# A change to a kernel

A Trainium2 kernel in Tile. Each change is traced through the code before it is run; then its result is given, and at the end why.

## The inputs

From the reference program:

~~~python
D_MODEL = 1024
BATCH = 1
SEQ = 512
DEPTH = 2
N_Q_HEADS = 8
N_KV_HEADS = 2
HEAD_DIM = 64
Q_GROUP = N_Q_HEADS // N_KV_HEADS
WINDOW = 128
BLOCK = 128
ROPE_THETA = 500000.0
ROT_DIM = HEAD_DIM // 4
ATTN_WIDTH = N_Q_HEADS * HEAD_DIM
KV_WIDTH = N_KV_HEADS * HEAD_DIM
NEG_INF = -1e30
CONV_WIDTH = D_MODEL // 2
CONV_K = 3
SSM_WIDTH = D_MODEL // 2
SSM_GROUP = 16
SSM_GROUPS = SSM_WIDTH // SSM_GROUP
SSM_STATE = 64
DT_MIN = 1e-3
DT_MAX = 1e-1
N_BRANCH = 3
GATE_WIDTH = N_BRANCH * D_MODEL
FFN_HIDDEN = -(-8 * D_MODEL // (3 * 256)) * 256
NORM_EPS = 1e-6
IN_SIZES = (ATTN_WIDTH, KV_WIDTH, KV_WIDTH, CONV_WIDTH, CONV_WIDTH, CONV_WIDTH, SSM_WIDTH, GATE_WIDTH)
IN_COLS = sum(IN_SIZES)
IN_SPLITS = tuple(int(v) for v in np.cumsum(IN_SIZES)[:-1])
kernel_name = "hybrid_gated_swa_conv_s5_block"
~~~

The reference program's inputs, by name, type and shape:

~~~text
x: float32 [1, 512, 1024]
norm_mix: float32 [2, 1024]
w_in: float32 [2, 1024, 5888]
b_gate: float32 [2, 3072]
attn_sinks: float32 [2, 8]
w_attn_o: float32 [2, 512, 1024]
conv_w: float32 [2, 3, 512]
w_conv_o: float32 [2, 512, 1024]
ssm_a_re: float32 [2, 32, 64]
ssm_a_im: float32 [2, 32, 64]
ssm_b_re: float32 [2, 32, 64, 16]
ssm_b_im: float32 [2, 32, 64, 16]
ssm_c_re: float32 [2, 32, 16, 64]
ssm_c_im: float32 [2, 32, 16, 64]
ssm_d: float32 [2, 512]
ssm_log_dt: float32 [2, 32]
w_ssm_glu: float32 [2, 512, 512]
w_ssm_o: float32 [2, 512, 1024]
w_mix_o: float32 [2, 1024, 1024]
norm_ffn: float32 [2, 1024]
w_ffn_in: float32 [2, 1024, 5632]
w_ffn_out: float32 [2, 2816, 1024]
norm_final: float32 [1024]
~~~

## The kernel

This version passes the check below.

~~~python
from contextlib import ExitStack
import numpy as np
import concourse.bass as bass
import concourse.tile as tile
from concourse import mybir
from concourse._compat import with_exitstack
F32 = mybir.dt.float32
F32R = mybir.dt.float32r
I32 = mybir.dt.int32
AF = mybir.ActivationFunctionType
ALU = mybir.AluOpType
PSUM = bass.MemoryType.PSUM
P = 128
D = 1024
S = 512
DEPTH = 2
KT = D // P
NH = 8
NKV = 2
HD = 64
NB = S // P
ROT = 16
HALF = ROT // 2
THETA = 500000.0
CW = 512
GRP = 16
NSTATE = 64
TJ = 4
NCK = S // TJ
FFN = 2816
EPS = 1e-6
SSM_AT = [
    (1, 2, 13, 15, 18, 22, 31),
    (14, 15, 17, 19, 22, 26, 32),
    (18, 19, 22, 24, 27, 30, 33),
    (23, 24, 27, 29, 31, 34, 35),
]
TAB_AT = [(0, 3), (20, 21)]
ATT_AT, ATT_LAG = (0, 1, 3, 5, 7), 4
FGROUPS = [(0, 8), (8, 16), (16, 18), (18, 22)]
OFF_K, OFF_V, OFF_CB, OFF_CC, OFF_CX, OFF_U, OFF_G = 512, 640, 768, 1280, 1792, 2304, 2816
V_NM, V_NF, V_BG, V_CW, V_SD, V_SK, V_LEN = 0, 8, 16, 40, 52, 56, 64
V_FIN = DEPTH * V_LEN
V_ALL = V_FIN + 8
@with_exitstack
def hybrid_kernel(ctx, tc, xin, wst, vec, ssp, ssb, sbt, cst, out):
    nc = tc.nc
    V, A, T = nc.vector, nc.scalar, nc.tensor
    cp = ctx.enter_context(tc.tile_pool(name="cp", bufs=1))
    wp = ctx.enter_context(tc.tile_pool(name="wp", bufs=3))
    up = ctx.enter_context(tc.tile_pool(name="up", bufs=1))
    ap = ctx.enter_context(tc.tile_pool(name="ap", bufs=1))
    sp = ctx.enter_context(tc.tile_pool(name="sp", bufs=2))
    ps = ctx.enter_context(tc.tile_pool(name="ps", bufs=1, space=PSUM))
    dr = ctx.enter_context(tc.tile_pool(name="dr", bufs=1, space=bass.MemoryType.DRAM))
    NU2 = 61
    NWP, NRAW, AHEAD = 3, 2, 2
    def u2(shape, dt=F32, name="u2"):
        return up.tile(shape, dt, tag="u2", bufs=NU2, name=name)
    def mmps(shape, name):
        return ps.tile(shape, F32, tag="mm", bufs=4, name=name)
    def auxps(shape, name):
        return ps.tile(shape, F32, tag="aux", bufs=4, name=name)
    def small(shape, name, dt=F32, bufs=2):
        return sp.tile(shape, dt, tag=name, bufs=bufs, name=name)
    vecs = cp.tile([P, V_ALL], F32, name="vecs")
    csts = cp.tile([P, 4 * P + NB * ROT + 2 * GRP], F32, name="csts")
    mask = csts[:, 0 : 3 * P]
    ident = csts[:, 3 * P : 4 * P]
    rope = csts[:, 4 * P : 4 * P + NB * ROT].rearrange("p (n two e) -> p n two e", n=NB, two=2)
    same_h = csts[:, 4 * P + NB * ROT :].rearrange("p (g h) -> p g h", g=2)
    ones = cp.tile([P, P], F32, name="ones")
    nc.gpsimd.memset(ones, 1.0)
    A.activation(small([P, 1], "warm"), ones[:, 0:1], AF.Square)
    pwarm = mmps([P, P], "pwarm")
    for _ in range(9):
        T.matmul(pwarm, ones, ones, start=True, stop=True)
    sizes = []
    for l in range(DEPTH):
        sizes += [1024] * 22
        for b in range(3):
            sizes += [1024] * KT + [S] * 12 if b == 2 else [1024] * 2 + [S, 1024] * 6 + [S] * 2
        sizes += [1024] * KT
        for f0, f1 in FGROUPS:
            sizes += [1024] * (2 * (f1 - f0)) + [1024] * (f1 - f0)
    sizes.append(1024)
    ready = []
    loaded = [0]
    raws = []
    def fetch_chunk(queue=nc.sync, parts=1):
        i = loaded[0]
        loaded[0] += 1
        raw = wp.tile([P, 1024], F32, tag="raw", bufs=NRAW, name="raw")
        n = sizes[i] // parts
        cuts = [slice(j * n, (j + 1) * n) for j in range(parts)]
        for c in cuts:
            dma = queue.dma_start(raw[:, c], wst[i, :, c])
        raws.append((raw, cuts))
        return dma
    def chunk_steps():
        if not raws:
            fetch_chunk()
        raw, cuts = raws.pop(0)
        hi = wp.tile([P, 1024], F32R, tag="whi", bufs=NWP, name="whi")
        lo = wp.tile([P, 1024], F32R, tag="wlo", bufs=NWP, name="wlo")
        for c in cuts:
            A.copy(hi[:, c], raw[:, c])
            yield
            V.tensor_tensor(out=lo[:, c], in0=raw[:, c], in1=hi[:, c].bitcast(F32), op=ALU.subtract)
            yield
        ready.append((hi, lo))
    def load_chunk():
        for _ in chunk_steps():
            pass
    def chunk():
        while len(ready) <= AHEAD and (raws or loaded[0] < len(sizes)):
            load_chunk()
        return ready.pop(0)
    def mm3(o, w, x, start, stop):
        (wh, wl), (xh, xl) = w, x
        for i, (a, b) in enumerate(((wh, xh), (wh, xl), (wl, xh))):
            T.matmul(o, a, b, start=start and i == 0, stop=stop and i == 2)
    def gemm(o, w, kcols, xs):
        n = len(xs)
        for k in range(n):
            c = kcols(k)
            mm3(o, (w[0][:, c], w[1][:, c]), xs[k], k == 0, k == n - 1)
    def split(src, scale, shape=(P, S), hi=None, lo=None, on_v=False):
        if hi is None:
            hi, lo = u2(list(shape), F32R, "hi"), u2(list(shape), F32R, "lo")
        if scale is None:
            A.copy(hi, src)
            V.tensor_tensor(out=lo, in0=src, in1=hi.bitcast(F32), op=ALU.subtract)
        else:
            if on_v:
                V.tensor_scalar(out=hi, in0=src, scalar1=scale, scalar2=None, op0=ALU.mult)
            else:
                A.activation(hi, src, AF.Copy, scale=scale)
            V.scalar_tensor_tensor(
                out=lo, in0=src, scalar=scale, in1=hi.bitcast(F32), op0=ALU.mult, op1=ALU.subtract
            )
        return hi, lo
    def norm_accumulate(x, ssum, n=S):
        sq = u2([P, n], F32, "sq")
        A.activation(sq, x, AF.Square)
        if ssum is None:
            return sq
        V.tensor_tensor(out=ssum, in0=ssum, in1=sq, op=ALU.add)
        return ssum
    def norm_steps(ssum, got, n=NB, bank=auxps):
        pm = bank([P, n], "pm")
        parts = ssum if isinstance(ssum, list) else [ssum]
        for i in range(n):
            for j, part in enumerate(parts):
                T.matmul(
                    pm[:, i : i + 1], part[:, i * P : (i + 1) * P], ones[:, 0:1],
                    start=j == 0, stop=j == len(parts) - 1,
                )
        ms = small([P, n], "n_ms")
        V.tensor_scalar(out=ms, in0=pm, scalar1=1.0 / D, scalar2=EPS, op0=ALU.mult, op1=ALU.add)
        half = small([P, n], "n_half", I32)
        V.tensor_scalar(out=half, in0=ms.bitcast(I32), scalar1=1, scalar2=None, op0=ALU.logical_shift_right)
        y0 = small([P, n], "n_y0", I32)
        V.tensor_scalar(out=y0, in0=half, scalar1=-1.0, scalar2=float(0x5F3759DF), op0=ALU.mult, op1=ALU.add)
        hs = small([P, n], "n_hs")
        V.tensor_scalar(out=hs, in0=ms, scalar1=-0.5, scalar2=None, op0=ALU.mult)
        y = y0.bitcast(F32)
        for it in range(3):
            t = small([P, n], f"n_t{it}")
            V.tensor_tensor(out=t, in0=y, in1=y, op=ALU.mult)
            V.tensor_tensor(out=t, in0=t, in1=hs, op=ALU.mult)
            yn = small([P, n], f"n_y{it + 1}")
            V.scalar_tensor_tensor(out=yn, in0=t, scalar=1.5, in1=y, op0=ALU.add, op1=ALU.mult)
            y = yn
        yield
        pr = bank([P, n * P], "pr")
        for i in range(n):
            T.transpose(pr[:, i * P : (i + 1) * P], y[:, i : i + 1].to_broadcast([P, P]), ident)
        got += [y, pr]
        yield
    def broadcast_of(pr, want_r2=False):
        rb = ap.tile([P, S], F32, tag="rb", bufs=2, name="rb")
        A.copy(rb, pr)
        r2 = None
        if want_r2:
            r2 = ap.tile([P, S], F32, tag="r2", bufs=1, name="r2")
            V.tensor_tensor(out=r2, in0=rb, in1=rb, op=ALU.mult)
        return rb, r2
    def vcol(l, base, i):
        return vecs[:, l * V_LEN + base + i : l * V_LEN + base + i + 1]
    def ts(out, in0, s1, s2, o0, o1=None):
        if s2 is None:
            V.tensor_scalar(out=out, in0=in0, scalar1=s1, scalar2=None, op0=o0)
        else:
            V.tensor_scalar(out=out, in0=in0, scalar1=s1, scalar2=s2, op0=o0, op1=o1)
        return out
    def tt(out, a, b, op):
        V.tensor_tensor(out=out, in0=a, in1=b, op=op)
        return out
    def stt(out, a, s, b, o0, o1):
        V.scalar_tensor_tensor(out=out, in0=a, scalar=s, in1=b, op0=o0, op1=o1)
        return out
    KC = lambda k: slice(k * P, (k + 1) * P)
    PARTS = [(g2, j) for g2 in range(2) for j in range(TJ)]
    def rows_of_part(g2, j):
        return slice((g2 * TJ + j) * GRP, (g2 * TJ + j + 1) * GRP)
    xt = [u2([P, S], F32, "x") for _ in range(KT)]
    fetch_chunk(nc.scalar, 2)
    for k in range(KT):
        nc.sync.dma_start(xt[k], xin[:, k])
        if k == 0:
            nc.sync.dma_start(vecs, vec)
        if k == 3:
            fetch_chunk()
    xg = []
    first = chunk_steps()
    with tc.manual_schedule(engines={mybir.EngineType.DVE, mybir.EngineType.Activation}):
        for k in range(KT):
            if k == 4:
                load_chunk()
                third = fetch_chunk()
            if k < 2:
                next(first)
            xg.append(split(xt[k], vcol(0, V_NM, k), on_v=k < 4))
            if k < 2:
                next(first)
            if k == 1:
                next(first, None)
    with tc.issue_after(third.ins):
        nc.sync.dma_start(csts, cst)
    def u_products(ssum):
        pus, got = [auxps([P, S], "pu") for _ in range(4)], []
        norm = norm_steps(ssum, got, bank=mmps)
        for kk in range(4):
            w = chunk()
            for k2 in range(2):
                k = 2 * kk + k2
                for o in range(4):
                    c = slice(k2 * S + o * P, k2 * S + (o + 1) * P)
                    mm3(pus[o], (w[0][:, c], w[1][:, c]), xg[k], k == 0, k == KT - 1)
                if k == 5:
                    next(norm)
        return pus, norm, got
    def u_evacuated(pus, norm, got):
        next(norm)
        rb, r2 = broadcast_of(got[1], True)
        uts = []
        for o in range(4):
            u = u2([P, TJ, NCK], F32, "uperm")
            tt(
                u.rearrange("p j c -> p c j"), pus[o].rearrange("p (c j) -> p c j", j=TJ),
                rb.rearrange("p (c j) -> p c j", j=TJ), ALU.mult,
            )
            ut = u2([P, 4, NCK], F32, "ut")
            for g2, jr in PARTS:
                (nc.sync if o == 3 else nc.gpsimd).dma_start(ut[rows_of_part(g2, jr)], u[g2::2, TJ - 1 - jr])
            uts.append(ut)
        return uts, got[0], rb, r2
    def q_products(pq, ws, kks, ns):
        for kk in kks:
            for n in ns:
                for k in (2 * kk, 2 * kk + 1):
                    c = slice((k % 2) * S, (k % 2) * S + S)
                    mm3(
                        pq[n], [xg[k][i][:, n * P : (n + 1) * P] for i in range(2)],
                        [ws[kk][i][:, c] for i in range(2)], k == 0, k == KT - 1,
                    )
    def first_products(ssum):
        u = u_products(ssum)
        pq, ws = [mmps([P, S], "pqb") for _ in range(NB - 1)], [chunk()]
        q_products(pq, ws, [0], range(NB - 1))
        u = u_evacuated(*u)
        ws.append(chunk())
        q_products(pq, ws, [1], range(NB - 1))
        pq.append(mmps([P, S], "pqb"))
        q_products(pq, ws, [0, 1], [NB - 1])
        return u + ((pq, ws),)
    load_chunk()
    ssum = None
    for k in range(KT):
        ssum = norm_accumulate(xt[k], ssum)
    uts, rcol, rb, r2, qprod = first_products(ssum)
    NQ = 16
    LQ = DEPTH * NQ
    sspt = cp.tile([P, 3, LQ], F32, name="sspt")
    with tc.issue_after(third.ins):
        nc.sync.dma_start(sspt, ssp)
    hb = cp.tile([P, DEPTH, 24], F32, name="hb")
    sink8 = cp.tile([P, DEPTH, NH], F32, name="sink8")
    for l in range(DEPTH):
        ts(sink8[:, l], vecs[:, l * V_LEN + V_SK : l * V_LEN + V_SK + NH], 8.0, None, ALU.mult)
        ts(hb[:, l], vecs[:, l * V_LEN + V_BG : l * V_LEN + V_BG + 24], 0.5, None, ALU.mult)
    _n = [0]
    def tiny(dt=F32, shape=(P, LQ)):
        _n[0] += 1
        return cp.tile(list(shape), dt, name=f"ssm_c{_n[0]}")
    def tmp(dt=F32, shape=(P, LQ)):
        return sp.tile(list(shape), dt, tag="ssm_tmp", bufs=8, name="ssm_tmp")
    MAGIC = 12582912.0
    def round_of(x, factor):
        k = tmp()
        ts(k, x, factor, MAGIC, ALU.mult, ALU.add)
        k2 = tmp()
        ts(k2, k, MAGIC, None, ALU.subtract)
        return k2
    def exp_of(x0):
        x = ts(tmp(), x0, -87.0, 88.0, ALU.max, ALU.min)
        k = round_of(x, 1.4426950408889634)
        f = stt(tmp(), k, -0.693359375, x, ALU.mult, ALU.add)
        f = stt(tmp(), k, 2.12194440e-4, f, ALU.mult, ALU.add)
        p = ts(tmp(), f, 1.0 / 5040, None, ALU.mult)
        q = tmp()
        for c in (1.0 / 720, 1.0 / 120, 1.0 / 24, 1.0 / 6, 0.5, 1.0):
            stt(q, p, c, f, ALU.add, ALU.mult)
            p, q = q, p
        e = ts(q, k, 127.0, 8388608.0, ALU.add, ALU.mult)
        ei = sp.tile([P, LQ], I32, tag="ssm_ei", bufs=1, name="ssm_ei")
        V.tensor_copy(ei, e)
        o = tiny()
        stt(o, p, 1.0, ei.bitcast(F32), ALU.add, ALU.mult)
        return o
    def sincos_of(y):
        k = round_of(y, 1.0 / (2 * np.pi))
        c1 = 6.28125
        c2 = 0.0019350051879882812
        c3 = 2 * np.pi - c1 - c2
        r = stt(tmp(), k, -c1, y, ALU.mult, ALU.add)
        r = stt(tmp(), k, -c2, r, ALU.mult, ALU.add)
        r = stt(tmp(), k, -c3, r, ALU.mult, ALU.add)
        h = ts(tmp(), r, 0.5, None, ALU.mult)
        h2 = tt(tmp(), h, h, ALU.mult)
        fact = [1.0]
        for i in range(1, 15):
            fact.append(fact[-1] * i)
        def poly(n0):
            cs = [(-1) ** i / fact[2 * i + n0] for i in range(7)]
            p = ts(tmp(), h2, cs[6], None, ALU.mult)
            for i in range(5, 0, -1):
                p = stt(tmp(), p, cs[i], h2, ALU.add, ALU.mult)
            return p, cs[0]
        p, c0 = poly(1)
        s = stt(tiny(), p, c0, h, ALU.add, ALU.mult)
        p, c0 = poly(0)
        c = ts(tiny(), p, c0, None, ALU.add)
        return double_angle(c, s)
    def double_angle(c, s):
        s2 = stt(tiny(), s, 2.0, c, ALU.mult, ALU.mult)
        t = tt(tmp(), s, s, ALU.mult)
        c2 = ts(tiny(), t, -2.0, 1.0, ALU.mult, ALU.add)
        return c2, s2
    a_re, a_im, logdt = sspt[:, 0], sspt[:, 1], sspt[:, 2]
    dt = exp_of(logdt)
    er = exp_of(tt(tiny(), a_re, dt, ALU.mult))
    c1_, s1_ = sincos_of(tt(tiny(), a_im, dt, ALU.mult))
    pw = cp.tile([P, 2, TJ + 1, LQ], F32, name="pw")
    V.memset(pw[:, 0, 0], 1.0)
    V.memset(pw[:, 1, 0], 0.0)
    tt(pw[:, 0, 1], er, c1_, ALU.mult)
    tt(pw[:, 1, 1], er, s1_, ALU.mult)
    for lo_, hi_, by in ((2, 3, 1), (3, 5, 2)):
        n = hi_ - lo_
        dst = [pw[:, i, lo_:hi_] for i in range(2)]
        src = [pw[:, i, lo_ - by : hi_ - by] for i in range(2)]
        m = [pw[:, i, by : by + 1].to_broadcast([P, n, LQ]) for i in range(2)]
        t1 = sp.tile([P, 4, LQ], F32, tag="pw_t1", bufs=1, name="pw_t1")
        t2 = sp.tile([P, 4, LQ], F32, tag="pw_t2", bufs=1, name="pw_t2")
        tt(t1[:, :n], src[0], m[0], ALU.mult)
        tt(t2[:, :n], src[1], m[1], ALU.mult)
        tt(dst[0], t1[:, :n], t2[:, :n], ALU.subtract)
        tt(t1[:, :n], src[0], m[1], ALU.mult)
        tt(t2[:, :n], src[1], m[0], ALU.mult)
        tt(dst[1], t1[:, :n], t2[:, :n], ALU.add)
    den = tt(tmp(), a_re, a_re, ALU.mult)
    d2 = tt(tmp(), a_im, a_im, ALU.mult)
    den = tt(tmp(), den, d2, ALU.add)
    rden = tiny()
    V.reciprocal(rden, den)
    nre = ts(tiny(), pw[:, 0, 1], -1.0, None, ALU.add)
    nim = pw[:, 1, 1]
    f_re, f_im = tiny(), tiny()
    t = tt(tmp(), nre, a_re, ALU.mult)
    t2 = tt(tmp(), nim, a_im, ALU.mult)
    t = tt(tmp(), t, t2, ALU.add)
    tt(f_re, t, rden, ALU.mult)
    t = tt(tmp(), nim, a_re, ALU.mult)
    t2 = tt(tmp(), nre, a_im, ALU.mult)
    t = tt(tmp(), t, t2, ALU.subtract)
    tt(f_im, t, rden, ALU.mult)
    cph, sph = c1_, s1_
    r4 = er
    for _ in range(2):
        cph, sph = double_angle(cph, sph)
        r4 = tt(tiny(), r4, r4, ALU.mult)
    pf = cp.tile([P, 2, TJ, LQ], F32, name="pf")
    fb = [f.unsqueeze(1).to_broadcast([P, TJ, LQ]) for f in (f_re, f_im)]
    p1 = [pw[:, i, 1 : TJ + 1] for i in range(2)]
    t1 = sp.tile([P, TJ, LQ], F32, tag="pw_t1", bufs=1, name="pw_t1")
    t2 = sp.tile([P, TJ, LQ], F32, tag="pw_t2", bufs=1, name="pw_t2")
    tt(t1, p1[0], fb[0], ALU.mult)
    tt(t2, p1[1], fb[1], ALU.mult)
    tt(pf[:, 0], t1, t2, ALU.subtract)
    tt(t1, p1[0], fb[1], ALU.mult)
    tt(t2, p1[1], fb[0], ALU.mult)
    tt(pf[:, 1], t1, t2, ALU.add)
    pft = auxps([P, 2, P], "pft")
    for i in range(2):
        T.transpose(pft[:, i], pf[:, i].rearrange("p j q -> p (j q)"), ident)
    pfs = cp.tile([P, 2, P], F32, name="pfs")
    A.copy(pfs, pft)
    pfd = dr.tile([TJ, DEPTH, NQ, 2, 2, NSTATE], F32, name="pfd")
    nc.sync.dma_start(pfd.rearrange("j l q i g s -> (j l q) (i g s)"), pfs.rearrange("p i n -> p (i n)"))
    bd = cp.tile([P, 2, NQ, 2, GRP], F32, name="bd")
    nc.gpsimd.memset(bd, 0.0)
    kpad = cp.tile([P, 2, 2 * TJ - 1, GRP], F32, name="kpad")
    nc.gpsimd.memset(kpad, 0.0)
    def cplx(o_re, o_im, a, b, t1, t2):
        tt(t1, a[0], b[0], ALU.mult)
        tt(t2, a[1], b[1], ALU.mult)
        tt(o_re, t1, t2, ALU.subtract)
        tt(t1, a[0], b[1], ALU.mult)
        tt(t2, a[1], b[0], ALU.mult)
        tt(o_im, t1, t2, ALU.add)
    def cplx_apart(o, a, b, shape, neg_im=False):
        t = u2([P, 2] + shape[1:], F32, "apt")
        t1, t2 = t[:, 0], t[:, 1]
        for i in range(2):
            tt(t1, a[0], b[i], ALU.mult)
            tt(t2, a[1], b[1 - i], ALU.mult)
            for g2 in range(2):
                rows = slice(g2 * 64, g2 * 64 + 64)
                if i == 0:
                    tt(o[0][rows, :, g2], t1[rows], t2[rows], ALU.subtract)
                elif neg_im:
                    stt(o[1][rows, :, g2], t1[rows], -1.0, t2[rows], ALU.mult, ALU.subtract)
                else:
                    tt(o[1][rows, :, g2], t1[rows], t2[rows], ALU.add)
    def ssm_params(l, store):
        qs = slice(l * NQ, (l + 1) * NQ)
        b_c = cp.tile([P, 4, NQ, GRP], F32, tag="b_c", name="b_c")
        with tc.issue_after(third.ins):
            nc.sync.dma_start(b_c, ssb[:, l])
        fb = [f[:, qs].unsqueeze(2).to_broadcast([P, NQ, GRP]) for f in (f_re, f_im)]
        cplx_apart([bd[:, 0], bd[:, 1]], [b_c[:, 0], b_c[:, 1]], fb, [P, NQ, GRP])
        store.append(b_c)
    def ssm_tables(l, half, store):
        nq = NQ // 2
        qs = slice(l * NQ + half * nq, l * NQ + (half + 1) * nq)
        tab = cp.tile([P, 2, nq, NCK], F32, tag="tab", name="tab")
        store.append(tab)
        tc_, tn_ = tab[:, 0], tab[:, 1]
        V.memset(tc_[:, :, 0:1], 1.0)
        V.memset(tn_[:, :, 0:1], 0.0)
        c, s = cph[:, qs], sph[:, qs]
        n = 1
        while n < NCK:
            t1 = u2([P, nq, NCK // 2], F32, "tabt")[:, :, :n]
            t2 = u2([P, nq, NCK // 2], F32, "tabt")[:, :, :n]
            ang = [v.unsqueeze(2).to_broadcast([P, nq, n]) for v in (c, s)]
            cplx(tc_[:, :, n : 2 * n], tn_[:, :, n : 2 * n], [tc_[:, :, :n], tn_[:, :, :n]], ang, t1, t2)
            n *= 2
            if n < NCK:
                s2, c2, t = small([P, nq], "ph_s"), small([P, nq], "ph_c"), small([P, nq], "ph_t")
                stt(s2, s, 2.0, c, ALU.mult, ALU.mult)
                tt(t, s, s, ALU.mult)
                ts(c2, t, -2.0, 1.0, ALU.mult, ALU.add)
                c, s = c2, s2
            if n == NCK // 2:
                yield
        yield
    def ssm_octet(l, o, ut, store, yso):
        b_c = store[0]
        bt, pt = u2([P, 2, 4, NSTATE], F32, "bt"), u2([P, 4, 2, NSTATE], F32, "pt")
        nc.sync.dma_start(bt, sbt[:, l, :, 4 * o : 4 * o + 4])
        for g2, j in PARTS:
            nc.sync.dma_start(
                pt[rows_of_part(g2, j)],
                pfd[j, l, 4 * o : 4 * o + 4, :, g2].unsqueeze(0).to_broadcast([GRP, 4, 2, NSTATE]),
            )
        qs = slice(4 * o, 4 * o + 4)
        q0 = l * NQ + 4 * o
        shape = [P, 4, TJ, GRP]
        apart = [P, 4, 2, TJ, GRP]
        flat = lambda x, q: x[:, q].rearrange("p g j h -> p (g j h)")
        def powers(j0):
            return [
                pw[:, i, j0 : j0 + TJ, q0 : q0 + 4].rearrange("p j q -> p q j").unsqueeze(3).to_broadcast(shape)
                for i in range(2)
            ]
        cl = [u2(apart, F32, "cl") for _ in range(2)]
        vt = [u2([P, 4, 2, NSTATE], F32, "vt") for _ in range(2)]
        for t in cl + vt:
            nc.gpsimd.memset(t, 0.0)
        cplx_apart(
            cl, [b_c[:, 2 + i, qs].unsqueeze(2).to_broadcast(shape) for i in range(2)], powers(0), shape, neg_im=True
        )
        yield
        cplx_apart(vt, [bt[:, i] for i in range(2)], [pt[:, :, i] for i in range(2)], [P, 4, NSTATE])
        yield
        pk = auxps([P, 2, TJ, GRP], "pk")
        for i in range(2):
            for q in range(4):
                T.matmul(
                    pk.rearrange("p g j h -> p (g j h)")[32 * q : 32 * q + 32],
                    bd[:, i, 4 * o + q].rearrange("p g h -> p (g h)"), flat(cl[i], q), start=i == 0, stop=i == 1,
                )
        stt(kpad[:, :, TJ - 1], same_h, vcol(l, V_SD, o), pk[:, :, 0], ALU.mult, ALU.add)
        A.copy(kpad[:, :, TJ:], pk[:, :, 1:])
        kd = dr.tile([2, GRP, 4, 2, (2 * TJ - 1) * GRP], F32, tag="kd", bufs=2, name="kd")
        nc.gpsimd.dma_start(
            kd.rearrange("g h q e n -> q (g h) (e n)"), kpad.rearrange("p g j h -> p (g j h)")
        )
        mt = u2([P, 4, 2, TJ * GRP], F32, "mt")
        for g2, jr in PARTS:
            nc.gpsimd.dma_start(
                mt[rows_of_part(g2, jr)],
                kd[g2, :, :, :, jr * GRP : (jr + TJ) * GRP],
            )
        yield
        pv = [auxps([P, 4, NCK], "pvv") for _ in range(2)]
        for i in range(2):
            for q in range(4):
                T.matmul(pv[i][:, q], vt[i][:, q].rearrange("p g s -> p (g s)"), ut[:, q], start=True, stop=True)
        tab = store[1 + o // 2]
        qt = slice((o % 2) * 4, (o % 2) * 4 + 4)
        tcs = [tab[:, i, qt] for i in range(2)]
        s4 = lambda name: u2([P, 4, NCK], F32, name)
        rt, w, t1, t2 = s4("s_r"), s4("s_w"), s4("s_t"), s4("s_t")
        A.copy(rt, r4[:, q0 : q0 + 4].unsqueeze(2).to_broadcast([P, 4, NCK]))
        V.memset(rt[:, :, 0:1], 0.0)
        z = [s4("s_z"), s4("s_z")]
        f2 = lambda x: x.rearrange("p q c -> p (q c)")
        for i in range(2):
            tt(t1, pv[i], tcs[0], ALU.mult)
            tt(t2, pv[1 - i], tcs[1], ALU.mult)
            tt(w, t1, t2, ALU.subtract if i else ALU.add)
            V.tensor_tensor_scan(
                out=f2(z[i]), data0=f2(rt), data1=f2(w), initial=0.0, op0=ALU.mult, op1=ALU.add
            )
        xs = [s4("s_x"), s4("s_x")]
        cplx(xs[0], xs[1], z, tcs, t1, t2)
        yield
        py = auxps([P, 4, NCK], "py")
        yj = u2([P, 4, NCK], F32, "yj")
        for q in range(4):
            T.matmul(py[:, q], mt[:, q].rearrange("p g n -> p (g n)"), ut[:, q], start=True, stop=False)
            for i in range(2):
                T.matmul(
                    py[:, q, 1:NCK], flat(cl[i], q), xs[i][:, q, 0 : NCK - 1], start=False, stop=(i == 1),
                )
        A.copy(yj, py)
        yd = u2([P, S], F32, "yd")
        for g2, j in PARTS:
            nc.gpsimd.dma_start(yd[g2::2, j * NCK : (j + 1) * NCK], yj[rows_of_part(g2, j)])
        yield
        y2 = u2([P, S], F32, "y2")
        A.activation(y2, yd, AF.Square)
        ts(y2, y2, 0.044715, 1.0, ALU.mult, ALU.add)
        tt(y2, y2, yd, ALU.mult)
        A.activation(y2, y2, AF.Tanh, scale=float(np.sqrt(2.0 / np.pi)))
        stt(yd, y2, 1.0, yd, ALU.add, ALU.mult)
        yield
        yso[o] = (yd, split(yd, 0.5))
        yield
    def ssm_layer(l, uts, yso):
        store = []
        ssm_params(l, store)
        yield
        octets = [ssm_octet(l, o, uts[o], store, yso) for o in range(4)]
        tabs = [ssm_tables(l, half, store) for half in range(2)]
        for t in range(max(SSM_AT[3]) + 1):
            for half in range(2):
                if t in TAB_AT[half]:
                    next(tabs[half])
            for o in range(4):
                if t in SSM_AT[o]:
                    next(octets[o])
            yield
    def turn(t_, n, nh):
        cs = rope[:, n, 0].unsqueeze(1).to_broadcast([P, nh, HALF])
        sn = rope[:, n, 1].unsqueeze(1).to_broadcast([P, nh, HALF])
        ta, tb = small([P, nh, HALF], f"ro_a{nh}"), small([P, nh, HALF], f"ro_b{nh}")
        td, te = small([P, nh, HALF], f"ro_c{nh}"), small([P, nh, HALF], f"ro_d{nh}")
        h1, h2 = t_[:, :, 0:HALF], t_[:, :, HALF:ROT]
        tt(ta, h1, cs, ALU.mult)
        tt(tb, h2, sn, ALU.mult)
        tt(td, h2, cs, ALU.mult)
        tt(te, h1, sn, ALU.mult)
        tt(h1, ta, tb, ALU.subtract)
        tt(h2, td, te, ALU.add)
        return t_.rearrange("p h d -> p (h d)")
    def q_rows(n, pq):
        q = ap.tile([P, NH, HD], F32, tag="qr", bufs=4, name="qr")
        A.activation(q, pq.rearrange("p (h d) -> p h d", d=HD), AF.Copy, scale=rcol[:, n : n + 1])
        return turn(q, n, NH)
    def kv_rows(n, pkv, vs):
        k_ = u2([P, 2 * NKV, HD], F32, "kr")
        r = rcol[:, n : n + 1]
        kin = pkv[:, 0:P].rearrange("p (h d) -> p h d", d=HD)
        for dup in range(2):
            A.activation(k_.rearrange("p (h two) d -> p h two d", two=2)[:, :, dup], kin, AF.Copy, scale=r)
        A.activation(vs[:, n], pkv[:, P : 2 * P], AF.Copy, scale=r)
        return turn(k_, n, 2 * NKV)
    def attention(l, n, qkf, vs, kt, ot):
        pq = auxps([P, 4, P], "pq")
        for j in range(4):
            T.transpose(pq[:, j], qkf[0][:, j * P : (j + 1) * P], ident)
        qt = split(pq, None, shape=(P, 4, P))
        pk = auxps([P, NKV, P], "pkt")
        for j in range(NKV):
            T.transpose(pk[:, j], qkf[1][:, j * P : (j + 1) * P], ident)
        toks = slice(n * P, (n + 1) * P)
        ko = slice((n % 2) * P, (n % 2) * P + P)
        split(pk, None, hi=kt[0][:, :, ko], lo=kt[1][:, :, ko])
        keys = slice(0, P) if n == 0 else slice(0, 2 * P)
        msk = mask[:, (n % 2) * P : (n % 2) * P + 256]
        yield
        def scores(k):
            st = [u2([P, 2, 256], F32, "st") for _ in range(2)]
            m8 = small([P, 4], "at_m")
            pS = [auxps([P, 2, 256], "pS") for _ in range(2)]
            for hp in range(2):
                for i, (a, b) in enumerate(((0, 0), (0, 1), (1, 0))):
                    for par in range(2):
                        rows = slice(64 * par, 64 * par + 64)
                        T.matmul(
                            pS[par][:, hp, keys], qt[a][rows, 2 * k + hp], kt[b][rows, k, keys],
                            start=i == 0, stop=i == 2,
                        )
            c = l * V_LEN + V_SK + 4 * k
            for h in range(4):
                V.tensor_tensor_reduce(
                    out=st[h // 2][:, h % 2, keys], in0=pS[h // 2][:, h % 2, keys], in1=msk[:, keys], scale=1.0,
                    scalar=sink8[:, l, 4 * k + h : 4 * k + h + 1], op0=ALU.add, op1=ALU.max,
                    accum_out=m8[:, h : h + 1],
                )
            sink = vecs[:, c : c + 4]
            nm = small([P, 4], "at_nm")
            ts(nm, m8, -0.125, None, ALU.mult)
            es = small([P, 4], "at_es")
            tt(es, sink, nm, ALU.add)
            A.activation(es, es, AF.Exp)
            rs = small([P, 4], "at_rs")
            for h in range(4):
                s_ = st[h // 2][:, h % 2, keys]
                A.activation(s_, s_, AF.Exp, scale=0.125, bias=nm[:, h : h + 1], accum_out=rs[:, h : h + 1])
            tt(rs, rs, es, ALU.add)
            V.reciprocal(rs, rs)
            for h in range(4):
                s_ = st[h // 2][:, h % 2, keys]
                A.activation(s_, s_, AF.Copy, scale=rs[:, h : h + 1])
            return st
        def turned(st):
            pts = []
            for kb in range(1 if n == 0 else 2):
                pT = auxps([P, 4, P], "pT")
                for h in range(4):
                    T.transpose(pT[:, h], st[h // 2][:, h % 2, kb * P : (kb + 1) * P], ident)
                pt = u2([P, 4, P], F32, "pt")
                A.copy(pt, pT)
                pts.append(pt)
            return pts
        def values(k, pts):
            po = auxps([P, 2, P], "po")
            for kb, pt in enumerate(pts):
                v = vs[:, n if kb == n % 2 else n - 1, k * HD : (k + 1) * HD]
                for par in range(2):
                    T.matmul(
                        po[64 * par : 64 * par + 64], v, pt[:, 2 * par : 2 * par + 2],
                        start=kb == 0, stop=kb == len(pts) - 1,
                    )
            for j in range(2):
                split(po[:, j], None, hi=ot[2 * k + j][0][:, toks], lo=ot[2 * k + j][1][:, toks])
        st0 = scores(0)
        yield
        st1 = scores(1)
        pt0 = turned(st0)
        yield
        values(0, pt0)
        pt1 = turned(st1)
        yield
        values(1, pt1)
        yield
    for l in range(DEPTH):
        if l > 0:
            uts, rcol, rb, r2, qprod = first_products(ssum)
        yso = [None] * 4
        side = [ssm_layer(l, uts, yso)]
        def aside():
            for g in list(side):
                if next(g, "end") == "end":
                    side.remove(g)
        def run(units):
            for _ in units:
                aside()
        pq, ws = qprod
        for kk in (2, 3):
            ws.append(chunk())
            q_products(pq, ws, [kk], range(NB))
            for _ in range(2):
                aside()
        qrs = [q_rows(n, pq[n]) for n in range(NB)]
        wkv = [chunk(), chunk()]
        vs = u2([P, NB, P], F32, "vs")
        kt = [ap.tile([P, NKV, 2 * P], F32R, tag=f"kt{i}", bufs=1, name=f"kt{i}") for i in range(2)]
        ot = [(u2([P, S], F32R, "oth"), u2([P, S], F32R, "otl")) for _ in range(4)]
        blocks = []
        for n in range(NB):
            pkv = auxps([P, 256], "pkv")
            for k in range(KT):
                c = slice((k % 4) * 256, (k % 4) * 256 + 256)
                mm3(
                    pkv, [xg[k][i][:, n * P : (n + 1) * P] for i in range(2)],
                    [wkv[k // 4][i][:, c] for i in range(2)], k == 0, k == KT - 1,
                )
            blocks.append(attention(l, n, [qrs[n], kv_rows(n, pkv, vs)], vs, kt, ot))
        def attention_layer():
            for t in range(3 * ATT_LAG + ATT_AT[-1] + 1):
                for n in range(NB):
                    if t - ATT_LAG * n in ATT_AT:
                        next(blocks[n])
                yield
        cv = []
        def conv_units():
            for m in range(4):
                pc = []
                for i in range(3):
                    w = chunk()
                    p_ = mmps([P, S], "pc")
                    gemm(p_, w, KC, xg)
                    pc.append(p_)
                    if i < 2:
                        yield
                z = u2([P, S], F32, "cz")
                tt(z, pc[0], r2, ALU.mult)
                tt(z, pc[1], z, ALU.mult)
                y = u2([P, S], F32, "cy")
                A.activation(y, z, AF.Copy, scale=vcol(l, V_CW, 2 * 4 + m))
                stt(y[:, 1:], z[:, : S - 1], vcol(l, V_CW, 4 + m), y[:, 1:], ALU.mult, ALU.add)
                stt(y[:, 2:], z[:, : S - 2], vcol(l, V_CW, m), y[:, 2:], ALU.mult, ALU.add)
                tt(y, pc[2], y, ALU.mult)
                tt(y, y, rb, ALU.mult)
                cv.append(split(y, None))
                yield
        merged = [None] * KT
        mg = [None] * KT
        def gate(b, m):
            pg = mmps([P, S], "pg")
            gemm(pg, chunk(), KC, xg)
            g = u2([P, S], F32, "g")
            tt(g, pg, rb, ALU.mult)
            A.activation(g, g, AF.Tanh, scale=0.5, bias=hb[:, l, b * 8 + m : b * 8 + m + 1])
            return g
        def project(b, m, op, g):
            py = mmps([P, S], "py")
            gemm(py, chunk(), KC, op)
            if merged[m] is None:
                merged[m] = u2([P, S], F32, "merged")
                stt(merged[m], g, 1.0, py, ALU.add, ALU.mult)
                return
            gv, pv = g, py
            if b == 2:
                gv = g.rearrange("p (c j) -> p c j", j=TJ)
                pv = py.rearrange("p (j c) -> p c j", j=TJ)
            stt(gv, gv, 1.0, pv, ALU.add, ALU.mult)
            tt(merged[m], merged[m], g, ALU.add)
            if b == 2:
                mg[m] = split(merged[m], 0.5)
        def branch_units(b, op):
            before = None
            for m in range(KT + 1):
                g = gate(b, m) if m < KT else None
                if before is not None:
                    project(b, m - 1, op, before)
                    yield
                before = g
        g2 = []
        def gate_units():
            for m in range(KT):
                g2.append(gate(2, m))
                yield
        side.insert(0, attention_layer())
        run(conv_units())
        run(branch_units(1, cv))
        run(branch_units(0, ot))
        run(gate_units())
        while side:
            aside()
        gl = []
        for m in range(4):
            pz = mmps([P, S], "pz")
            gemm(pz, chunk(), KC, [y[1] for y in yso])
            sg = u2([P, S], F32, "sg")
            A.activation(sg, pz, AF.Tanh, scale=0.5)
            stt(sg, sg, 1.0, yso[m][0], ALU.add, ALU.mult)
            gl.append(split(sg, 0.25))
        for m in range(KT):
            project(2, m, gl, g2[m])
        xres, xg2, ssum = [], [], None
        for m in range(KT):
            w = chunk()
            px = mmps([P, S], "px")
            gemm(px, w, lambda k: slice(k * P, (k + 1) * P), mg)
            xo = u2([P, S], F32, "xres")
            nc.sync.dma_start(xo, (xin if l == 0 else xspill)[:, m])
            tt(xo, xo, px, ALU.add)
            xres.append(xo)
            xg2.append(split(xo, vcol(l, V_NF, m)))
            ssum = norm_accumulate(xo, ssum)
        rs_ = []
        norm2 = norm_steps(ssum, rs_)
        last_layer = l == DEPTH - 1
        if not last_layer:
            xspill = dr.tile([P, KT, S], F32, name="xspill")
        xg, ssum = [], None
        for gi, (f0, f1) in enumerate(FGROUPS):
            hid = []
            for f in range(f0, f1):
                pg, pu = mmps([P, S], "pfg"), mmps([P, S], "pfu")
                for p_ in (pg, pu):
                    w = chunk()
                    gemm(p_, w, KC, xg2)
                    if f == 0:
                        next(norm2)
                if f == 0:
                    rb2, _ = broadcast_of(rs_[1])
                ga, ub, th = u2([P, S], F32, "ga"), u2([P, S], F32, "ub"), u2([P, S], F32, "th")
                tt(ga, pg, rb2, ALU.mult)
                A.activation(th, ga, AF.Tanh, scale=0.5)
                tt(ub, pu, rb2, ALU.mult)
                stt(ga, th, 1.0, ga, ALU.add, ALU.mult)
                tt(ga, ga, ub, ALU.mult)
                hid.append(split(ga, 0.5))
            nk = f1 - f0
            last = gi == len(FGROUPS) - 1
            per = 8 // nk
            wos = []
            def ffn_out(m, toks, ssum):
                px = mmps([P, toks.stop - toks.start], "pfo")
                j = m % per * nk
                gemm(
                    px, wos[m // per], lambda k: slice((j + k) * P, (j + k + 1) * P),
                    [[v[i][:, toks] for i in range(2)] for v in hid],
                )
                xm = xres[m][:, toks]
                tt(xm, xm, px, ALU.add)
                if not last:
                    return None
                if not last_layer:
                    nc.sync.dma_start(xspill[:, m], xm)
                    xg.append(split(xm, vcol(l + 1, V_NM, m)))
                if last_layer and toks.start and m == 0:
                    return [ssum, norm_accumulate(xm, None, toks.stop - toks.start)]
                return norm_accumulate(xm, ssum, toks.stop - toks.start)
            if not (last and last_layer):
                for m in range(KT):
                    if m % per == 0:
                        wos.append(chunk())
                    ssum = ffn_out(m, slice(0, S), ssum)
                continue
            halves = [slice(0, S // 2), slice(S // 2, S)]
            rs_ = [[], []]
            for m in range(KT):
                if m % per == 0:
                    wos.append(chunk())
                ssum = ffn_out(m, halves[0], ssum)
            def outputs(toks, r, on_v):
                pr = r[1]
                rb = u2([P, S // 2], F32, "rbo")
                A.copy(rb, pr)
                for m in list(range(2 * on_v, KT, 2)) + list(range(0, 2 * on_v, 2)):
                    y = u2([P, 2, S // 2], F32, "yout")
                    for j in range(2):
                        g = vecs[:, V_FIN + m + j : V_FIN + m + j + 1]
                        if m < 2 * on_v:
                            stt(y[:, j], xres[m + j][:, toks], g, pr, ALU.mult, ALU.mult)
                        else:
                            A.activation(y[:, j], xres[m + j][:, toks], AF.Copy, scale=g)
                            nc.gpsimd.tensor_tensor(out=y[:, j], in0=y[:, j], in1=rb, op=ALU.mult)
                    nc.sync.dma_start(out[:, m : m + 2, toks], y)
            norm0 = norm_steps(ssum, rs_[0], NB // 2)
            ssum = None
            for m in range(KT - 1, -1, -1):
                if m == per - 1:
                    wos[0] = chunk()
                ssum = ffn_out(m, halves[1], ssum)
                if m in (KT - 1, KT - 4):
                    next(norm0)
            outputs(halves[0], rs_[0], 1)
            for _ in norm_steps(ssum, rs_[1], NB // 2):
                pass
            outputs(halves[1], rs_[1], 3)
def _perm():
    o = np.arange(4)[:, None, None]
    h = np.arange(GRP)[None, :, None]
    g = np.arange(8)[None, None, :]
    return ((8 * o + g) * GRP + h).reshape(-1)
def _pkc(w, c0, c1):
    k = w.shape[0] // P
    return w[:, c0:c1].reshape(k, P, c1 - c0).transpose(1, 0, 2).reshape(P, -1)
def _weights(i):
    pm = _perm()
    chunks = []
    for l in range(DEPTH):
        w = i["w_in"][l]
        wu = w[:, OFF_U : OFF_U + CW][:, pm]
        for kk in range(4):
            chunks.append(_pkc(wu[kk * 256 : (kk + 1) * 256], 0, CW))
        for kk in range(4):
            chunks.append(_pkc(w[kk * 256 : (kk + 1) * 256], 0, 512))
        for kk in range(2):
            chunks.append(_pkc(w[kk * 512 : (kk + 1) * 512], OFF_K, OFF_K + 256))
        for m in range(4):
            for off in (OFF_CC, OFF_CX, OFF_CB):
                chunks.append(_pkc(w, off + m * P, off + (m + 1) * P))
        wg = i["w_ssm_glu"][l][pm][:, pm]
        outs = {0: i["w_attn_o"][l], 1: i["w_conv_o"][l], 2: i["w_ssm_o"][l][pm]}
        for b in (1, 0, 2):
            gates = [_pkc(w, OFF_G + b * D + m * P, OFF_G + b * D + (m + 1) * P) for m in range(KT)]
            outp = [_pkc(outs[b], m * P, (m + 1) * P) for m in range(KT)]
            if b == 2:
                chunks += gates + [_pkc(wg, m * P, (m + 1) * P) for m in range(4)] + outp
            else:
                chunks.append(gates[0])
                for m in range(KT - 1):
                    chunks += [gates[m + 1], outp[m]]
                chunks.append(outp[KT - 1])
        for m in range(KT):
            chunks.append(_pkc(i["w_mix_o"][l], m * P, (m + 1) * P))
        fi, fo = i["w_ffn_in"][l], i["w_ffn_out"][l]
        for f0, f1 in FGROUPS:
            for f in range(f0, f1):
                chunks.append(_pkc(fi, f * P, (f + 1) * P))
                chunks.append(_pkc(fi, FFN + f * P, FFN + (f + 1) * P))
            rows = fo[f0 * P : f1 * P]
            per = 8 // (f1 - f0)
            for m in range(0, KT, per):
                chunks.append(np.concatenate([_pkc(rows, (m + j) * P, (m + j + 1) * P) for j in range(per)], 1))
    chunks.append(chunks[-4])
    st = np.zeros((len(chunks), P, 1024), np.float32)
    for n, c in enumerate(chunks):
        st[n, :, : c.shape[1]] = c
    return st
def _layout(i):
    a = {}
    a["xin"] = np.ascontiguousarray(i["x"][0].T.reshape(KT, P, S).transpose(1, 0, 2))
    a["wst"] = _weights(i)
    pm = _perm()
    vec = np.zeros((P, V_ALL), np.float32)
    for l in range(DEPTH):
        b = l * V_LEN
        vec[:, b + V_NM : b + V_NM + 8] = i["norm_mix"][l].reshape(KT, P).T
        vec[:, b + V_NF : b + V_NF + 8] = i["norm_ffn"][l].reshape(KT, P).T
        vec[:, b + V_BG : b + V_BG + 24] = i["b_gate"][l].reshape(24, P).T
        vec[:, b + V_CW : b + V_CW + 12] = i["conv_w"][l].reshape(12, P).T
        vec[:, b + V_SD : b + V_SD + 4] = i["ssm_d"][l].reshape(4, P).T
        vec[:, b + V_SK : b + V_SK + 8] = i["attn_sinks"][l].reshape(NKV, 2, 2).transpose(0, 2, 1).reshape(1, NH)
    vec[:, V_FIN:] = i["norm_final"].reshape(KT, P).T
    a["vec"] = vec
    ssp = np.zeros((P, 3, DEPTH * 16), np.float32)
    for n, name in enumerate(("ssm_a_re", "ssm_a_im")):
        ssp[:, n] = i[name].reshape(DEPTH, 16, 2, NSTATE).transpose(2, 3, 0, 1).reshape(P, -1)
    ld = np.repeat(i["ssm_log_dt"].reshape(DEPTH, 16, 2, 1), NSTATE, axis=3)
    ssp[:, 2] = ld.transpose(2, 3, 0, 1).reshape(P, -1)
    a["ssp"] = ssp
    ssb = np.zeros((P, DEPTH, 4, 16, GRP), np.float32)
    for n, name in enumerate(("ssm_b_re", "ssm_b_im")):
        ssb[:, :, n] = i[name].reshape(DEPTH, 16, 2, NSTATE, GRP).transpose(2, 3, 0, 1, 4).reshape(P, DEPTH, 16, GRP)
    for n, name in enumerate(("ssm_c_re", "ssm_c_im")):
        ssb[:, :, 2 + n] = i[name].reshape(DEPTH, 16, 2, GRP, NSTATE).transpose(2, 4, 0, 1, 3).reshape(P, DEPTH, 16, GRP)
    a["ssb"] = ssb
    sbt = np.zeros((2, TJ, GRP, DEPTH, 2, 16, NSTATE), np.float32)
    for n, name in enumerate(("ssm_b_re", "ssm_b_im")):
        sbt[:, :, :, :, n] = i[name].reshape(DEPTH, 16, 2, NSTATE, GRP).transpose(2, 4, 0, 1, 3)[:, None]
    a["sbt"] = sbt.reshape(P, DEPTH, 2, 16, NSTATE)
    q = np.arange(P)[:, None]
    kj = np.arange(P)[None, :]
    own, before = (np.where(ok, 0.0, -8e30).astype(np.float32) for ok in (kj <= q, kj > q))
    mask = np.concatenate([own, before, own], 1)
    inv = (np.float32(THETA) ** (-np.arange(0, ROT, 2, dtype=np.float32) / np.float32(ROT))).astype(np.float32)
    ang = (np.arange(S, dtype=np.float32)[:, None] * inv[None, :]).astype(np.float64)
    rope = np.stack([np.cos(ang), np.sin(ang)], 1).astype(np.float32)
    rope = rope.reshape(NB, P, 2, HALF).transpose(1, 0, 2, 3).reshape(P, -1)
    same = np.tile(np.eye(2 * GRP, dtype=np.float32), (4, 1))
    a["cst"] = np.concatenate([mask, np.eye(P, dtype=np.float32), rope, same], 1)
    return a
def kernel(**inputs):
    import concourse.bacc as bacc
    from concourse.bass_utils import run_bass_kernel_spmd
    arrays = _layout({k: np.asarray(v) for k, v in inputs.items()})
    nc = bacc.Bacc("TRN2", target_bir_lowering=False, num_devices=1)
    args = [
        nc.dram_tensor(n, arrays[n].shape, F32, kind="ExternalInput").ap()
        for n in ("xin", "wst", "vec", "ssp", "ssb", "sbt", "cst")
    ]
    args.append(nc.dram_tensor("out", (P, KT, S), F32, kind="ExternalOutput").ap())
    with tile.TileContext(nc, schedule_with_timeline_sim=True) as tc:
        hybrid_kernel(tc, *args)
    r = run_bass_kernel_spmd(nc, [arrays], core_ids=[0])
    o = r.results[0]["out"]
    return np.ascontiguousarray(o.transpose(1, 0, 2).reshape(D, S).T)[None]
~~~

## The check

Each version is built for the chip and then run in the instruction-level simulator with its race detector on. The run must end, and the outputs must be finite and agree with the reference within bounds. A version can fail by a data race, a semaphore race, a deadlock, NaN or inf, wrong values, a read of memory that it has not written, or a refusal by the build. The simulator fills memory that was never written with NaN and refuses most reads of bytes that still belong to an earlier tile. Tile gives a tile its slot at its first write; tiles of one tag take their slots in the order in which the code first writes them, while other ready work may be reordered; a deadlock over slots is found when the kernel is built.

## Change 1, to the kernel above

~~~diff
--- before.py
+++ after.py
@@ -53,7 +53,7 @@
     sp = ctx.enter_context(tc.tile_pool(name="sp", bufs=2))
     ps = ctx.enter_context(tc.tile_pool(name="ps", bufs=1, space=PSUM))
     dr = ctx.enter_context(tc.tile_pool(name="dr", bufs=1, space=bass.MemoryType.DRAM))
-    NU2 = 61
+    NU2 = 52
     NWP, NRAW, AHEAD = 3, 2, 2
     def u2(shape, dt=F32, name="u2"):
         return up.tile(shape, dt, tag="u2", bufs=NU2, name=name)
~~~

### Trace

1. The diff has one hunk: `NU2 = 61` becomes `NU2 = 52`. `NU2` is read only in `up.tile(shape, dt, tag="u2", bufs=NU2, name=name)`, so the tag "u2" in SBUF loses 9 slots. A full-size tile is `[P, S]` F32, 2048 bytes per partition, so about 18 KiB per partition is given back. PSUM banks, the "raw"/"whi"/"wlo" tags, shapes and indices are unchanged.

2. Space: the total only shrinks, and no operand changes shape or dtype. That closes at once.

3. Question: does any point of the program need more than 52 u2 tiles together? The timeline comes first. The q loop calls `aside()` four times: the SSM runs its params, then t=0, 1, 2. `side.insert(0, attention_layer())` follows. `conv_units` yields 12 times, giving SSM t=3..14 and attention t=0..11. `branch_units(1, cv)` yields 8 times: SSM t=15..22, attention t=12..19. Branch 0 takes SSM t=23..30 and the gate units finish it.

4. First trip, conv's start: `xg` is 8 pairs, 16 tiles. `uts` is 4, `vs` 1 and the "kr" tiles 4. Octet 0 after its stages 0 and 1 keeps `cl` (2) and `vt` (2). That is 29. Conv and attention temporaries add a few, so it stays well under 52.

5. Middle trip, the first yield of branch 1. `xg` is 16, because later gates still run `gemm(pg, chunk(), KC, xg)`. `vs` is 1. `cv` is 4 pairs, 8 tiles, read by every later `project(1, m, cv, ...)`. `ot` is 8: block 0 wrote them all by attention t=7, and branch 0 reads them. `merged[0]` and the gate for m=1 add 2. Sum: 35.

6. Attention t=12 in the same `aside()`: block 2 has passed its third stage (t=11) and holds two `pt` and `st1`'s two tiles. Block 3 runs its first stage, and `qt = split(pq, None, ...)` adds 2. Its "kr" tile becomes free. Sum: 41.

7. SSM side at t=14: octet 0 holds `ut`, `cl` 2, `vt` 2, `mt`, 6 in all. Octet 1 has just run its first stage: `ut`, `bt`, `pt`, `cl` 2, `vt` 2, 7 in all. Octets 2 and 3 hold one `ut` each. That makes 15 and a total of 56, already above 52.

8. At t=15 octet 0 runs `pv`, its last use of `vt` (minus 2). It then writes `rt`, `w`, `t1`, `t2` and both `z` before `rt` and `w` are last read by the second `tensor_tensor_scan`. Total: 60, which fits in 61.

9. Question: can later ready work release tiles early enough? First writes within a tag keep code order, so only instructions that need no new u2 tile help. Block 2's `values(0, pt0)` can release two `pt`, and transposes of `st1` could release two more. Counted at the first write of `z[1]`, that leaves 60 - 4 = 56.

10. The rest cannot go. Octet 1's `bt`, `pt`, `vt` need `cplx_apart`, whose `t = u2(..., "apt")` comes later in the tag. Block 3's `qt` needs `st` tiles from `scores`. `cv` and the held gate need later `merged[m]` and `g` tiles. `ot` and `xg` need gates and projections still further on. `uts` wait for `py`, which reads `xs`, itself later. `rt`, `w`, `t1`, `t2`, `z[0]` and `z[1]` are in the recurrence. At least 56 are held against 52 slots.

11. A later place, SSM t=19: `xg` 16, `vs`, `cv` 8, `ot` 8, `merged` 5 and one gate give 39. Block 3 holds 4. The octets hold 1 + 10 + 7 + 1 = 19. The code-order count of 62 exceeds the passing 61, but block 3's `values(0)` needs no new u2 tile and can release its two `pt` early, which gives 60. That resolves the disagreement, and 60 is also above 52.

12. Correctness of data is not touched: a tile without a slot waits for a release, it does not overwrite. The slot wait is therefore the only fault. In layer 0, by the first `aside()` of branch 1 at the latest, a u2 first write needs a release that depends on that write itself. This cycle exists on every schedule with slots taken in code order, and the forecast is a slot deadlock found when the kernel is built.

Verdict before the run: it deadlocks (chance of passing: 4 in 100).

### Result

The version deadlocked.

~~~text
DeadlockException: Deadlock detected!
Tile tab_2579 (needed by I-2580, InstMemset from kernel.py::451) is waiting for a slot of tag 'tab' (without tag= or offset=, a tile's tag is its name) of pool 'cp' (bufs=1); all of that tag's slots are held by tab_683.
Tile b_c_7113 (needed by I-7114, InstDMACopy from kernel.py::441) is waiting for a slot of tag 'b_c' (without tag= or offset=, a tile's tag is its name) of pool 'cp' (bufs=1); all of that tag's slots are held by b_c_672.
Tile ph_s_2618 (needed by I-2621, InstTensorScalarPtr from kernel.py::201) is waiting for a slot of tag 'ph_s' (without tag= or offset=, a tile's tag is its name) of pool 'sp' (bufs=2); all of that tag's slots are held by ph_s_2590, ph_s_2604.
Tile ph_c_2619 (needed by I-2623, InstTensorScalarPtr from kernel.py::195) is waiting for a slot of tag 'ph_c' (without tag= or offset=, a tile's tag is its name) of pool 'sp' (bufs=2); all of that tag's slots are held by ph_c_2591, ph_c_2605.
Tile pS_2125 (needed by I-2127, InstMatmult from kernel.py::625) is waiting for a slot of tag 'aux' of pool 'ps' (bufs=4); all of that tag's slots are held by pT_2108, pT_2115, pvv_2001, pvv_2002.
Tile s_t_2014 (needed by I-2020, InstTensorTensor from kernel.py::198) is waiting for a slot of tag 'u2' of pool 'up' (bufs=52); all of that tag's slots are held by bt_1870, cl_1881, cl_1882, cl_811, cl_812, g_1963, hi_118, hi_1225, hi_124, hi_129, hi_133, hi_1389, hi_143, hi_147, hi_151, hi_155, hi_1604, hi_1806, hi_1992, lo_119, lo_1226, lo_125, lo_130, lo_134, lo_1390, lo_144, lo_148, lo_152, lo_156, lo_1605, lo_1807, lo_1993, merged_1985, mt_1757, oth_900, oth_902, oth_904, oth_906, otl_901, otl_903, otl_905, otl_907, pt_1871, s_r_2011, s_t_2013, ut_372, ut_383, ut_394, ut_405, vs_897, vt_ [cut]
Tile pg_2236 (needed by I-2243, InstMatmult from kernel.py::122) is waiting for a slot of tag 'mm' of pool 'ps' (bufs=4); all of that tag's slots are held by pg_2044, pg_2159, py_2078, py_2193.
[cut]
~~~

## Trying a fix

Steps 7 to 10 found it: `s_t_2014`, octet 0's `t2`, waits for "u2" (`bufs=52`) beside `bt_1870`, four `cl`, `mt_1757`, `g_1963` and `merged_1985`; the list is cut. `SSM_AT` must keep octet work out of branch 1, covering step 11 too.

~~~diff
--- before.py
+++ after.py
@@ -31,7 +31,7 @@
 EPS = 1e-6
 SSM_AT = [
-    (1, 2, 13, 15, 18, 22, 31),
-    (14, 15, 17, 19, 22, 26, 32),
-    (18, 19, 22, 24, 27, 30, 33),
+    (1, 2, 4, 6, 8, 22, 31),
+    (5, 7, 9, 10, 12, 26, 32),
+    (22, 23, 24, 25, 27, 30, 33),
     (23, 24, 27, 29, 31, 34, 35),
 ]
~~~

Octets 0 and 1 shrink to one `yd` each before branch 1, and octets 2 and 3 hold only `ut`. Branch 1's code-order peak becomes 45 + 4 = 49. Conv peaks near 48; t=25 peaks at 33 + 10 + 5 + 2 = 50. `tab` is still rewritten after both early scans. `NU2` stays 52. The margin is only two slots, so a missed temporary, or an ordering fault in the moved DMAs, is the remaining risk. Chance of passing: 87 in 100.

The patched version passed the check.

The pass bears out the cause and the moved octet stages as one patch; no run tested a single row, and the patched version was not run on a chip. For the check it cures the fault, with `NU2` still 52. It gives up octet work beside attention from t=15 to t=21. "must keep octet work out of branch 1" is too strong: t=22 there still runs octet 2's first stage. A separate tag for `ot` was not tried; its 8 slots would take back 8 of the 9 that the change gave up.

## Why change 1 failed

A slot frees only after its tile's last use, and first writes within a tag keep code order. A cycle therefore forms when the tiles that cannot be released before the next first write already fill all the slots. Before the change, the 61 slots of `NU2 = 61` protected these lines: they covered the 56 needed at `z[1]` and the later peaks.

On a chip. The build stops while the instructions are being ordered, so no program exists and nothing reaches a chip.

The trace in hindsight. The forecast was right, by the right cause. Steps 7 to 10 decided it.

Step 11 overstates the floor in "which gives 60". Its code-order 62 recounts correctly, but besides the two `pt`, `st1`'s two tiles can go after transposes into "aux", as step 9 allowed. That gives 58, which is still above 52, so the forecast stands.

The result settles step 9's doubt: block 2's `pt` and `st` tiles are absent from the printed holders, and two `pT` tiles are held instead. The patched version shows that 52 slots are enough once no octet stage runs from t=15 to t=21.

To carry over. When `bufs` of a tag shared by many long-lived tiles is cut, count the live tiles at each peak in first-write order, and subtract only those whose last uses can run without a later slot of that tag, needed directly or through a wait on another tag. Compare that floor, not the code-order count, with the new `bufs`.
